# A change to a kernel

A Trainium2 kernel in Tile. Each change is traced through the code before it is run; then its result is given, and at the end why.

## The inputs

From the reference program:

~~~python
D_MODEL = 2048
BATCH = 1
SEQ = 1024
DEPTH = 1
PLE_DIM = 256
ATTN_WIDTH = D_MODEL // 2
POOL_WIDTH = D_MODEL - ATTN_WIDTH
HEAD_DIM = 64
N_HEADS = ATTN_WIDTH // HEAD_DIM
N_KV_HEADS = max(1, N_HEADS // 8)
KV_GROUP = N_HEADS // N_KV_HEADS
WINDOW = 128
BLOCK = WINDOW
POOL_WINDOWS = (2, 4, 8, 16)
N_POOL_GROUPS = len(POOL_WINDOWS)
POOL_GROUP_DIM = POOL_WIDTH // N_POOL_GROUPS
REL_BUCKETS = 32
REL_MAX_DIST = 128
LN_EPS = 1e-5
DEEPNORM_ALPHA = (2.0 * DEPTH) ** 0.25
DEEPNORM_BETA = (8.0 * DEPTH) ** -0.25
Q_COLS = N_HEADS * HEAD_DIM
KV_COLS = N_KV_HEADS * HEAD_DIM
SPLIT_SIZES = (Q_COLS, KV_COLS, KV_COLS, ATTN_WIDTH, POOL_WIDTH, POOL_WIDTH)
SPLIT_POINTS = tuple(int(c) for c in np.cumsum(SPLIT_SIZES)[:-1])
IN_COLS = int(sum(SPLIT_SIZES))
kernel_name = "hymba_swa_sink_pool_deepnorm"
_drawn_inputs = setup_inputs
def setup_inputs(seed: int = 0) -> dict:
    key = jax.random.key(seed)
    ks = jax.random.split(key, 14)
    f32 = jnp.float32
    x = jax.random.normal(ks[0], (BATCH, SEQ, D_MODEL), f32)
    p = jax.random.normal(ks[1], (DEPTH, BATCH, SEQ, PLE_DIM), f32)
    w_in = jax.random.normal(ks[2], (DEPTH, D_MODEL, IN_COLS), f32) * D_MODEL ** -0.5
    b_in = jax.random.normal(ks[3], (DEPTH, IN_COLS), f32) * 0.02
    w_out = jax.random.normal(ks[4], (DEPTH, D_MODEL, D_MODEL), f32) * (D_MODEL ** -0.5 * DEEPNORM_BETA)
    attn_sinks = jax.random.normal(ks[5], (DEPTH, N_HEADS), f32) * 0.5
    rel_bias = jax.random.normal(ks[6], (REL_BUCKETS, N_HEADS), f32) * 0.1
    w_pool = jax.random.normal(ks[7], (DEPTH, N_POOL_GROUPS, POOL_GROUP_DIM, POOL_GROUP_DIM), f32) * POOL_GROUP_DIM ** -0.5
    pool_scale = 1.0 + 0.1 * jax.random.normal(ks[8], (DEPTH, POOL_WIDTH), f32)
    w_ple = jax.random.normal(ks[9], (DEPTH, PLE_DIM, D_MODEL), f32) * PLE_DIM ** -0.5
    w_gate_ple = jax.random.normal(ks[10], (DEPTH, D_MODEL, D_MODEL), f32) * D_MODEL ** -0.5
    ln_gain = 1.0 + 0.02 * jax.random.normal(ks[11], (DEPTH, D_MODEL), f32)
    ln_bias = 0.02 * jax.random.normal(ks[12], (DEPTH, D_MODEL), f32)
    return {"x": x, "p": p, "w_in": w_in, "b_in": b_in, "w_out": w_out,
            "attn_sinks": attn_sinks, "rel_bias": rel_bias, "w_pool": w_pool,
            "pool_scale": pool_scale, "w_ple": w_ple, "w_gate_ple": w_gate_ple,
            "ln_gain": ln_gain, "ln_bias": ln_bias}
def setup_inputs(seed=0):
    import zlib
    import numpy as np
    out = dict(_drawn_inputs(seed))
    spreads = {}
    factors = {'b_in': 8.0,
     'attn_sinks': 61.315,
     'rel_bias': 26.333,
     'pool_scale': 3.58,
     'ln_gain': 8.44,
     'ln_bias': 8.442}
    for name, (base, spread) in spreads.items():
        noise = np.random.default_rng([zlib.crc32(name.encode()), seed]).standard_normal(out[name].shape)
        drawn = base * np.exp(spread * noise) if base else spread * noise
        out[name] = __import__('jax').numpy.asarray(drawn.astype(out[name].dtype))
    for name, factor in factors.items():
        out[name] = (out[name] * factor).astype(out[name].dtype)
    return out
~~~

## The kernel

This version passes the check below. Parts that the changes do not touch are left out, as marked.

~~~python
from contextlib import ExitStack
import numpy as np
import concourse.bass as bass
import concourse.tile as tile
from concourse import mybir
from concourse.masks import make_identity
F32 = mybir.dt.float32
F32R = mybir.dt.float32r
AF = mybir.ActivationFunctionType
ALU = mybir.AluOpType
PSUM = bass.MemoryType.PSUM
DRAM = bass.MemoryType.DRAM
P = 128
T = 512
H = 4 * P
D = 2048
NB = 16
ALPHA = 2.0 ** 0.25
EPS = 1e-5
NEG = -1e30
Q0, KB, VB, GA0, U0, GP0 = 0, 8, 9, 10, 18, 26
C_BIN, C_PS, C_G, C_B, C_SINK, C_HEAD, C_N = 0, 34, 42, 58, 74, 138, 202
UNITS = {"p1": "b11", "p2": "b21", "p6": "t2", "p5": "t1", "p7": "t3", "p3": "b22", "p4": "t4"}
ALONE = ("p1", "p2", "p6", "p5", "p7", "p3", "p4")
BESIDE = ("p1", "p2", "p5", "p6", "p7", "p3", "p4")
PLAIN = ("a11", "a12", "a21", "a22")
BANKS = ("qa", "qb"), ("qa", "qb"), ("sc", "sc")
F1, F2 = 768, 256
RAWS = 5
EARLY = (0, 1, 6, 7)
class Job:
    def __init__(self, w, b0, b1, half, first, done, tokens=2 * T, plain=False, ahead=None):
        self.ahead, self.filled, self.mean, self.wait = ahead, False, False, 4
        self.w, self.b, self.half, self.first, self.done = w, (b0, b1), half, first, done
        self.tokens, self.plain = tokens, plain
class Layer:
    def __init__(self, ctx, tc, x, p, win, wgate, wout, wple, wpool, cst, rel, out):
# ... lines 38 to 54 left out
        self.cst = self.fix.tile([P, C_N], F32, name="cst")
# ... lines 56 to 62 left out
    def pool(self, n, b, ctx=None, **k):
        return (ctx or self.ctx).enter_context(self.tc.tile_pool(name=n, bufs=b, **k))
    def work_pool(self, n, b, ctx):
        return self.pool(n, b, ctx, side="right", reuse_waits="tile")
    def name(self, s):
        self.n += 1
        return f"{s}_{self.n}"
    def tile(self, pool, shape, tag, dt=F32, **k):
        return pool.tile(list(shape), dt, name=self.name(tag), tag=tag, **k)
    def slot(self, dt=F32):
        return self.tile(self.slots, [P, self.slot_n], "s", dt)
    def extra(self, dt=F32):
        return self.tile(self.extras, [P, T], "e", dt)
    def bank(self, tag, bufs, shape=(P, T)):
        return self.tile(self.ps, shape, tag, bufs=bufs)
    def scratch(self, s):
        n = self.name(s)
        return self.dram.tile([P, 2 * T], F32, name=n, tag=n)
    def c(self, i, n=1):
        return self.cst[:, i : i + n]
    def tt(self, out, a, b, op, eng=None):
        return (eng or self.nc.vector).tensor_tensor(out=out, in0=a, in1=b, op=op)
    def ident_act(self, out, a, bias=0.0, scale=1.0):
        self.nc.scalar.activation(out, a, AF.Identity, bias=bias, scale=scale)
    def lo(self, out, a, hi):
        return self.tt(out, a, hi.bitcast(F32), ALU.subtract)
    def mark(self, engine, ins):
        self.latest[engine] = ins.ins
        return ins
    def load(self, out, src):
        self.nc.sync.dma_start(out=out, in_=src)
        return out
    def aside(self, out, src):
        self.nc.gpsimd.dma_start(out=out, in_=src)
    def fetch(self, src, extra=False):
        s = self.extra() if extra else self.slot()
        return self.load(s[:, : src.shape[-1]], src)
    def split(self, src, extra=False):
        n = src.shape[-1]
        hi, lo = ((self.extra if extra else self.slot)(F32R)[:, :n] for _ in range(2))
        self.nc.scalar.copy(out=hi, in_=src)
        self.lo(lo, src, hi)
        return hi, lo
    def after(self, n, fn):
        self.todo.setdefault(self.clock + n, []).append(fn)
    def tick(self):
        self.clock += 1
        for fn in self.todo.pop(self.clock, []):
            fn()
    def later(self, n, fn):
        def run():
            with ExitStack() as ctx:
                for ins in self.latest.values():
                    ctx.enter_context(self.tc.issue_after(ins))
                fn()
        self.after(n, run)
    def drain(self):
        while self.todo:
            self.tick()
    def mm3(self, ps, w, x, start, stop):
        (wh, wl), (xh, xl) = w, x
        mm = self.nc.tensor.matmul
        mm(ps, wh, xh, start=start, stop=False, skip_group_check=True)
        mm(ps, wh, xl, start=False, stop=False, skip_group_check=True)
        return mm(ps, wl, xh, start=False, stop=stop, skip_group_check=True)
    def add(self, *jobs):
        order = PLAIN if jobs[0].plain else ALONE if len(jobs) == 1 else BESIDE
        self.groups.append((jobs, order))
        self.seq += [(j, o) for o in order for j in jobs]
    def feed_raw(self, until=None):
        while self.to_feed:
            job, i = self.to_feed[0]
            if self.ring[-RAWS] not in self.freed and (until is None or (until, 1) in self.ring):
                return
            self.to_feed.pop(0)
            t = self.tile(self.rp, [P, 2 * H], "raw")
            self.raw.setdefault(job, []).append(t)
            self.load(t, job.w[job.b[i], job.half])
            self.ring.append((job, i))
    def three_sums(self, job):
        r0, r1 = self.raw[job]
        a11, a21, a22 = r0[:, :H], r1[:, :H], r1[:, H:]
        s1 = self.s1[job] = self.tile(self.sp, [P, H], "s1")
        self.tt(s1, a21, a22, ALU.add)
        self.tt(a21, a11, a21, ALU.subtract)
        self.tt(a11, s1, a11, ALU.subtract)
    def make_unit(self, i):
# ... lines 150 to 158 left out
        if o in ("p5", "p6"):
            if job not in self.s1:
                self.three_sums(job)
            if job not in self.all_sums:
                self.all_sums.add(job)
                L.tt(a12, a12, a11, ALU.subtract)
        src = {"p1": a11, "p2": a12, "p5": self.s1.get(job), "p6": a11, "p7": a21, "p3": a12, "p4": a22,
               "a11": a11, "a12": a12, "a21": a21, "a22": a22}[o]
        hi, lo = self.tile(self.wp, [P, H], "wh", F32R), self.tile(self.wp, [P, H], "wl", F32R)
        self.unit_latest = [self.copy(hi, src).ins, L.lo(lo, src, hi).ins]
        behind.close()
        self.unit[i] = (hi, lo)
        if o in ("p3", "a12", "p4", "a22"):
            self.freed.add((job, int(o in ("p4", "a22"))))
    def units_to(self, n):
        while self.n_split < min(n, len(self.seq)):
            self.make_unit(self.n_split)
            self.n_split += 1
    def take(self):
        i = self.n_used
        self.n_used += 1
        self.units_to(i + 4)
        return self.unit.pop(i)
    def split_unit(self, u, src):
        hi, lo = self.x_set[u] = tuple(self.tile(self.xp[u], [P, 4, self.F], f"{u}{s}", F32R) for s in "hl")
        i = 0
        for r in src:
            cast = self.split_part(u, i, r)
            i += r.shape[1] if len(r.shape) == 3 else 1
        return cast if src else None
    def split_part(self, u, i, r):
        h, l = (t[:, i : i + r.shape[1]] if len(r.shape) == 3 else t[:, i] for t in self.x_set[u])
        cast = self.copy(h, r)
        self.lo(l, r, h)
        return cast
    def two(self):
        return self.tile(self.twos, [P, 2, self.F], "two")
    def set_from(self, get, F, keep=None, first=None, by=None):
        nc = self.nc
        r = {}
        def fetch(u, part=None):
            h, k = int(u[2]) - 1, 2 * (int(u[1]) - 1)
            if not part:
                r[u] = [self.two() for _ in range(2)]
            for i, t in enumerate(r[u]):
                src = get(h, k + i)
                if part is None:
                    (by or (nc.sync if first else nc.scalar)).dma_start(out=t, in_=src)
                elif i == 0 and part < 2:
                    self.load(t[:, part], src[:, part])
                elif i == 1 and part == 2:
                    self.load(t, src)
        def sub(u, a, b, place):
            out = []
            for k in range(2):
                o = r[place][k] if place else self.two()
                self.tt(o, r[a][k], r[b][k], ALU.subtract)
                if keep:
                    self.load(keep[u][k], o)
                out.append(o)
            r[u] = out
        split = lambda u: self.split_unit(u, r[u])
        def begin():
            self.F = F
            if first:
                first(fetch, r)
                return
            for i, u in enumerate(("b11", "b21", "b12", "b22")):
                self.later(1 + 2 * i, lambda u=u: fetch(u))
        def s0():
            if not first:
                split("b11")
        def s1():
            cast = split("b21")
            if first:
                self.gather_behind.append(cast.ins)
            sub("t1", "b12", "b11", "b11")
        def s2():
            split("t1")
            sub("t2", "b22", "t1", None if keep else "t1")
        def s3():
            split("t2")
            sub("t3", "b22", "b12", "b12")
        def s4():
            split("t3")
            sub("t4", "b21", "t2", "b21")
        return [begin, s0, s1, s2, s3, s4, lambda: split("b22"), lambda: split("t4")]
    def set_kept(self, get, keep):
        r = {}
        def fetch(i):
            if i < 7:
                u = UNITS[BESIDE[i]]
                h, k = int(u[2:] or 1) - 1, 2 * (int(u[1]) - 1)
                r[u] = []
                for n in range(2):
                    src = keep[u][n] if u in keep else get(h, k + n)
                    r[u] += [self.fetch(src[:, m]) for m in range(2)]
        def step(i):
            u = UNITS[BESIDE[i]]
            self.split_unit(u, r.pop(u))
            fetch(i + 2)
        def begin():
            self.F = T
            fetch(0)
            fetch(1)
        return [begin] + [lambda i=i: step(i) for i in range(7)]
    def pool_sums(self, i, m, keep):
        at = [(4 + i, 0), (4 + i, 1), (6 + i, 0), (6 + i, 1)]
        r = []
        def make():
            b11, b12, b21, b22 = r
            self.tt(b11, b12, b11, ALU.subtract)
            self.tt(b12, b22, b12, ALU.subtract)
            self.tt(b22, b22, b11, ALU.subtract)
            self.tt(b21, b21, b22, ALU.subtract)
            for u, t in (("t1", b11), ("t3", b12), ("t2", b22), ("t4", b21)):
                self.aside(keep[u][i][:, m], t)
        self.after(2, lambda: r.extend(self.fetch(self.cc[k][:, m, h * T : h * T + T]) for k, h in at))
        self.later(4, make)
    def set_by_twos(self, get, keep):
        r = {}
        def fetch(i):
            if i < 7:
                u = UNITS[BESIDE[i]]
                h, k = int(u[2:] or 1) - 1, 2 * (int(u[1]) - 1)
                r[u] = [self.load(self.two(), keep[u][n] if u in keep else get(h, k + n)) for n in range(2)]
        def step(i):
            u = UNITS[BESIDE[i]]
            self.split_unit(u, r.pop(u))
            fetch(i + 3)
        def begin():
            self.F = T
            fetch(0)
            self.after(3, lambda: fetch(1))
            self.after(6, lambda: fetch(2))
        return [begin] + [lambda i=i: step(i) for i in range(7)]
    def gather(self, dst, ps, first):
        if first:
            with ExitStack() as behind:
                if self.gather_behind:
                    behind.enter_context(self.tc.issue_after(self.gather_behind.pop()))
                self.mark("ACT", self.nc.scalar.copy(out=dst, in_=ps))
        else:
            self.mark("DVE", self.tt(dst, dst, ps, ALU.add))
    def add_to(self, dst, ps, first):
        self.gather(dst, ps, False)
    def finished(self, job, i, t):
        if job.first is None or job.filled:
            job.done(job.b[i], t)
            return
        self.nc.gpsimd.dma_start(out=t, in_=job.first(job.b[i]), accum_op=ALU.add)
        if job.ahead:
            job.ahead(job.b[i])
        self.later(job.wait, lambda: job.done(job.b[i], t))
    def run_group(self, g, steps=(), then=None, before=None):
        jobs, order = self.groups[g]
        st = {}
        for i, job in enumerate(jobs):
            st[job] = dict(tags=BANKS[i], out=[self.new_part(b) for b in job.b], filled=job.filled)
        for step in steps[:1]:
            step()
        for i, o in enumerate(order):
            if before:
                before(i, 0)
            for step in steps[i + 1 : i + 2]:
                step()
            for n, job in enumerate(jobs):
                if before and n:
                    before(i, n)
                self.product(job, o, st[job])
                self.feed_raw()
                self.tick()
            if then:
                then(i)
    def product(self, job, o, s):
# ... lines 334 to 342 left out
        with self.in_turn("PE"):
            for k in range(4):
                f = slice(k * P, (k + 1) * P)
                mm = self.mm3(ps, (wh[:, f], wl[:, f]), (xh[:, k], xl[:, k]), k == 0 and o in s, k == 3 and mean is None)
        if self.turn.get("PE"):
# ... lines 348 to 366 left out
    def run_plain(self, g):
        nc = self.nc
        (job,), order = self.groups[g]
        for i in range(2):
            ps = self.bank(BANKS[0][i], 2)[:, :F2]
            final = job.mean and i
            for u in range(2):
                wh, wl = self.take()
                for k in range(4):
                    f = slice(k * P, (k + 1) * P)
                    mm = self.mm3(ps, (wh[:, f], wl[:, f]), self.x_plain(4 * u + k), u + k == 0, False)
                if final and not u:
                    t = self.new_part(job.b[i])
                    nc.tensor.matmul(ps, self.ident, t, start=False, stop=False, skip_group_check=True)
                if u:
                    mm = self.less_mean(ps, F1)
                self.mark("PE", mm)
                self.feed_raw()
                if u and final:
                    job.done(job.b[i], ps)
                    nc.vector.tensor_copy(out=t, in_=ps)
                elif u:
                    t = self.new_part(job.b[i])
                    self.add_to(t, ps, False)
                    job.done(job.b[i], t)
                self.tick()
    def k_build(self, g, src):
        nc = self.nc
        s, o = slice(64 * g, 64 * g + 64), slice(64 - 64 * g, 128 - 64 * g)
        if not self.kk:
            self.kk = [self.tile(self.kv, [P, 2 * T], f"k{i}", F32R) for i in "hl"]
        for h in range(2):
            kf = src[h]
            self.ident_act(kf[s], kf[s], self.c(C_BIN + KB)[s])
            kh, kl = (t[:, h * T : h * T + T] for t in self.kk)
            for d in (s, o):
                nc.scalar.copy(out=kh[d], in_=kf[s])
            for d in (s, o):
                self.lo(kl[d], kf[s], kh[s])
    def v_build(self, g, src):
        nc = self.nc
        def build(h):
            vf = src[h]
            ps = self.bank(*((("tr", 1), ("sc", 2))[g and not h]), (P, 4, 2, 64))
            for i in range(4):
                nc.tensor.transpose(ps[:, i].rearrange("p g d -> p (g d)"), vf[:, i * P : (i + 1) * P], self.ident)
            v = self.vv[h] = self.tile(self.kv, [P, 4, P], f"v{h}", F32R)
            nc.scalar.copy(out=v[:, :, 0:64], in_=ps[:, :, g])
            self.lo(v[:, :, 64:128], ps[:, :, g], v[:, :, 0:64])
        for h in src:
            self.ident_act(src[h], src[h], self.c(C_BIN + VB))
            self.after(2 + h * (g == 0), lambda h=h: build(h))
    def queries(self, j, c):
        self.ident_act(c, c, self.b8[:, j : j + 1], 0.125)
        self.load(self.qd[j], c.rearrange("p h t -> p (h t)"))
    def heads(self, h, j):
        nc, g = self.nc, j // 4
        st = self.tile(self.sm, [P, 64], "st")
        mx, neg, sk, den, rec = (st[:, 8 * i : 8 * i + 8] for i in range(5))
        rq, qs, sc, pt, pv, pre, bias = [], [], {}, {}, {}, [], []
        def begin():
            rq.append(self.fetch(self.qd[j][:, h * T : h * T + T]))
            bias.append(self.slot()[:, :T].rearrange("p (e k) -> p e k", e=2))
            self.load(bias[0], self.rel[j])
        def split():
            q = rq[0]
            qs.extend([self.slot(F32R), self.slot(F32R)])
            a, b = slice(0, 64), slice(64, 128)
            nc.scalar.copy(out=qs[0][a, :T], in_=q[a, :T])
            self.lo(qs[0][b, :T], q[a, :T], qs[0][a, :T])
            nc.scalar.copy(out=qs[1][b, :T], in_=q[b, :T])
            self.lo(qs[1][a, :T], q[b, :T], qs[1][b, :T])
        def k0(bq):
            return P if h == 0 and bq == 0 else 0
# ... lines 441 to 453 left out
        def shift(bq):
            f = slice(2 * bq, 2 * bq + 4)
            nc.vector.tensor_scalar(out=neg[:, f], in0=mx[:, f], scalar1=-1.0, scalar2=None, op0=ALU.mult)
            self.tt(sk[:, f], self.c(C_SINK + 8 * j + 2 * bq, 4), neg[:, f], ALU.add)
            nc.scalar.activation(sk[:, f], sk[:, f], AF.Exp)
        def softmax(bq):
            z, h2 = k0(bq), slice(2 * bq, 2 * bq + 2)
            for e in range(2):
                i = 2 * bq + e
                nc.scalar.activation(sc[bq][:, e, z:], sc[bq][:, e, z:], AF.Exp, bias=neg[:, i : i + 1],
                                     accum_out=den[:, i : i + 1])
            self.tt(den[:, h2], den[:, h2], sk[:, h2], ALU.add)
            nc.vector.reciprocal(out=rec[:, h2], in_=den[:, h2])
            old, cur = sc[bq][:, :, 0:P], sc[bq][:, :, P:]
            if z == 0:
                self.tt(cur, old, cur, ALU.add, nc.gpsimd)
        def share(bq):
            cur = sc[bq][:, :, P:]
            for e in range(2):
                i = 2 * bq + e
                nc.scalar.activation(cur[:, e], cur[:, e], AF.Copy, scale=rec[:, i : i + 1])
# ... lines 475 to 525 left out
    def gate_ahead(self, j):
        self.got["ga", j] = [self.fetch(self.pre[j][:, h * T : h * T + T]) for h in range(2)]
    def gate_attn(self, j, c):
        nc = self.nc
        nc.scalar.activation(c, c, AF.Silu, bias=self.c(C_BIN + GA0 + j))
        for h, pre in enumerate(self.got.pop(("ga", j))):
            self.tt(c[:, h], pre, c[:, h], ALU.mult)
        self.aside(self.cc[j // 2][:, j % 2], c.rearrange("p h t -> p (h t)"))
    def gate_pool(self, j, c):
        nc = self.nc
        nc.scalar.activation(c, c, AF.Silu, bias=self.c(C_BIN + GP0 + j))
        self.load(self.sgp[j], c.rearrange("p h t -> p (h t)"))
# ... lines 538 to 583 left out
    def in_turn(self, eng):
        ctx = ExitStack()
        if self.turn.get(eng):
            ctx.enter_context(self.tc.issue_after(self.turn[eng]))
        return ctx
    def copy(self, out, a):
        with self.in_turn("ACT"):
            ins = self.nc.scalar.copy(out=out, in_=a)
        if self.turn.get("ACT"):
            self.turn["ACT"] = ins.ins
        return ins
    def ple_load(self, i):
        self.ple_raw[i] = self.load(self.two(), self.wple[i].rearrange("p (b t) -> p b t", b=2))
    def ple_inputs(self):
        first = self.ple_raw[0] = self.two()
        w = self.wple[0].rearrange("p (b t) -> p b t", b=2)
        self.load(first[:, 0], w[:, 0])
        p = [self.two() for _ in range(2)]
        for h in range(2):
            for k in range(2):
                self.load(p[h][:, k], self.p[h][:, k])
        self.load(first[:, 1], w[:, 1])
        return p
    def ple_begin(self, p):
        part = lambda u, s, dt: self.tile(self.xp[u], [P, 4, T], f"{u}{s}", dt)
# ... lines 609 to 613 left out
        for h in range(2):
            for k in range(2):
                hi, lo = (t[:, 2 * h + k] for t in self.ple_p)
                self.nc.scalar.copy(out=hi, in_=p[h][:, k])
                self.lo(lo, p[h][:, k], hi)
        self.ple_split(1)
    def ple_split(self, n):
        i = EARLY[n]
        raw = self.ple_raw[i // 2][:, i % 2]
        hi, lo = (t[:, n] for t in self.ple_w)
        self.nc.scalar.copy(out=hi, in_=raw)
        self.lo(lo, raw, hi)
    def ple_half(self, n, h, tags):
# ... lines 627 to 634 left out
        for b in range(2):
            out = self.copy(self.ple_out[(2 * n + b) % 4][:, h], ps[b])
        if not n:
            self.turn["ACT"] = out.ins
# ... lines 639 to 641 left out
    def embed_in(self, r=None):
        if not r:
            r = []
            for i in range(4):
                self.after(1 + 2 * i, lambda i=i: r.append(self.fetch(self.p[i // 2][:, i % 2])))
            self.later(9, lambda: self.embed_in(r))
            return
        self.pp = {}
        for h in range(2):
            for k in range(2):
                r_ = r[2 * h + k]
                hi, lo = ((self.extra if 4 * h + 2 * k + i < 6 else self.slot)(F32R)[:, :T] for i in range(2))
                self.nc.scalar.copy(out=hi, in_=r_)
                self.lo(lo, r_, hi)
                self.pp[h, k] = (hi, lo)
    def embed_w(self, i):
        def make(r):
            self.we[i] = [t.rearrange("p (b k m) -> p b k m", b=2, k=2) for t in self.split(r)]
        if i not in EARLY:
            r = self.fetch(self.wple[i // 2][:, (i % 2) * T : (i % 2) * T + T])
            self.later(2, lambda: make(r))
    def embed(self, j, c):
        nc = self.nc
        nc.scalar.activation(c, c, AF.Sigmoid)
        x = self.got.pop(("x", j))
        ple = self.got.pop(("ple", j), None)
        def rest(h):
            if ple:
                ps = ple[h]
            else:
                ps = self.bank("sc", 2)
                for k in range(2):
                    self.mm3(ps, tuple(t[:, j % 2, k] for t in self.we[j // 2]), self.pp[h, k], k == 0, k == 1)
            self.tt(c[:, h], c[:, h], ps, ALU.mult)
            nc.vector.scalar_tensor_tensor(out=c[:, h], in0=x[h], scalar=ALPHA, in1=c[:, h], op0=ALU.mult, op1=ALU.add)
            if h:
                self.load(self.r[j], c.rearrange("p h t -> p (h t)"))
        for h in range(2):
            self.later(1 + 2 * (j % 2) + h, lambda h=h: rest(h))
        if j % 2 and not ple:
            self.after(1, lambda: self.embed_w(j // 2 + 1))
    def embed_ahead(self, j):
        self.got["x", j] = [self.fetch(self.xb(h, j)) for h in range(2)]
        if j // 2 in EARLY:
            self.got["ple", j] = [self.fetch(self.ple[j][:, h * T : h * T + T]) for h in range(2)]
    def xb(self, h, k):
        return self.x[h, k // 2][:, k % 2]
    def centre_weights(self, at, by):
        nc = self.nc
        cells = [(b, h) for b in range(NB) for h in range(2)]
        sums = self.fix.tile([P, 8, NB], F32, name="wsum")
        mean = self.fix.tile([P, 8], F32, name="wmean")
        now = []
        def fetch(b, h):
            now.append(self.load(self.tile(self.cw, [P, H], "cw"), self.wout[b, 0][:, h * H : h * H + H]))
        def add_up(b, h):
            k = now.pop().rearrange("p (k m) -> p k m", k=4)
            nc.vector.reduce_sum(sums[:, 4 * h : 4 * h + 4, b : b + 1], k, axis=mybir.AxisListType.X)
        def take_mean():
            nc.vector.reduce_sum(mean.rearrange("p (k b) -> p k b", b=1), sums, axis=mybir.AxisListType.X)
            nc.vector.tensor_scalar(out=mean, in0=mean, scalar1=1.0 / D, scalar2=None, op0=ALU.mult)
        def centre(b, h):
            w = now.pop()
            k = w.rearrange("p (k m) -> p k m", k=4)
            m = mean[:, 4 * h : 4 * h + 4].rearrange("p (k m) -> p k m", m=1).broadcast_to([P, 4, P])
            self.tt(k, k, m, ALU.subtract)
            self.load(self.wc[b, 0][:, h * H : h * H + H], w)
        for step in (add_up, centre):
            for c in cells:
                self.after(at, lambda c=c: fetch(*c))
                self.later(at + 2, lambda c=c, step=step: step(*c))
                at += by if step is centre and c[0] % 3 else 2
            if step is add_up:
                self.later(at + 1, take_mean)
                at += 2
    def mean_to_subtract(self, total, w, cut):
        nc = self.nc
        nc.gpsimd.memset(w.bitcast(F32), 1.0 / 64)
        self.norm_spread(dict(cut=cut), total, self.ones, total, -1.0 / D)
        h = F1 // 2
        step = self.one["new"]("q")[:, :h]
        self.tt(step, total[:, h:F1], total[:, :h], ALU.subtract)
        self.z, self.w64, self.total = {}, w, total
        a, b = slice(0, 64), slice(64, P)
        zs = [self.tile(self.twos, [P, 2, h], "two", F32R).rearrange("p h t -> p (h t)") for _ in range(2)]
        hi = self.one["new"]("hi")
        for at, src in ((0, total[:, :h]), (h, step), (F1, total[:, F1:])):
            n = src.shape[-1]
            z = self.z[at] = zs[at // F1][:, at % F1 : at % F1 + n]
            nc.scalar.copy(out=hi[b, :n], in_=src[b])
            nc.scalar.copy(out=z[a], in_=src[a])
            self.tt(z[b], src[b], hi[b, :n].bitcast(F32), ALU.subtract)
    def less_mean(self, ps, k):
        return self.nc.tensor.matmul(ps, self.w64, self.z[k], start=False, stop=True, skip_group_check=True)
    def norm_begin(self, n, at, new):
        return dict(n=n, at=at, new=new, d={}, parts=[], cut=[(i, min(i + T, n)) for i in range(0, n, T)])
    def norm_square(self, L, j, d, wait=1):
        L["d"][j] = d
        last = len(L["d"]) == NB
        q = L["new"]("sq" if not L["parts"] else "q")
        self.nc.scalar.activation(q, d, AF.Square)
        if not L["parts"] or (last and not L["at"] == 0):
            L["parts"].append(q)
        else:
            self.later(wait, lambda: self.tt(L["parts"][0], L["parts"][0], q, ALU.add))
    def norm_sums(self, sums, a, first, last):
        for b in range(a.shape[-1] // P):
            self.nc.tensor.matmul(sums[:, b : b + 1], a[:, b * P : (b + 1) * P], self.ones[:, 0:1], start=first and b == 0, stop=last,
                                  skip_group_check=True)
    def norm_spread(self, L, out, w, src, scale=1.0):
        for i, e in L["cut"]:
            ps = self.bank("sc", 2)[:, : e - i]
            self.nc.tensor.matmul(ps, w, src[:, i:e], start=True, stop=True)
            self.nc.scalar.activation(out[:, i:e], ps, AF.Copy, scale=scale)
    def norm_scale(self, L, wait=0):
        nc, n = self.nc, L["n"] // P
        st = self.tile(self.sm, [P, 64], "st")
        var, rstd = st[:, :n], st[:, 32 : 32 + n]
        sums = self.bank("pv", 1, (P, 16))
        for i, a in enumerate(L["parts"]):
            self.norm_sums(sums, a, i == 0, i == len(L["parts"]) - 1)
        nc.vector.tensor_scalar(out=var, in0=sums[:, :n], scalar1=1.0 / D, scalar2=EPS, op0=ALU.mult, op1=ALU.add)
        self.tt(rstd, var, self.mhalf[:, :n], ALU.pow, nc.gpsimd)
        dg = L["new"]("dg")
        if wait:
            for b in range(n):
                f = slice(b * P, b * P + P)
                nc.scalar.activation(dg[:, f], self.ident, AF.Copy, scale=rstd[:, b : b + 1])
        else:
            each = [t.broadcast_to([P, n, P]) for t in (self.ident.rearrange("p (b t) -> p b t", b=1), rstd.rearrange("p (b t) -> p b t", t=1))]
            self.tt(dg[:, : n * P].rearrange("p (b t) -> p b t", b=n), *each, ALU.mult)
        if wait:
            L["a"] = L["parts"][0]
            self.later(wait, lambda: self.norm_spread(L, L["a"], self.ones, dg))
        else:
            L["a"] = self.bank("sc", 2)[:, : L["n"]]
            nc.tensor.matmul(L["a"], self.ones, dg[:, : L["n"]], start=True, stop=True)
    def norm_out(self, L, j):
        d = L["d"].pop(j)
        self.tt(d, d, L["a"], ALU.mult)
        self.ident_act(d, d, self.c(C_B + j), self.c(C_G + j))
        for i, e in L["cut"]:
            h, f = divmod(L["at"] + i, T)
            (self.aside if j < NB - 2 else self.load)(self.out[h, j][:, f : f + e - i], d[:, i:e])
    def norm_out_two(self, L, j, d, other):
        n = L["n"]
        a = L["a"].rearrange("p (o t) -> p o t", o=1).broadcast_to([P, 2, n])
        self.tt(d, d, a, ALU.mult)
        for i, by in enumerate((None, other)):
            g, b = self.c(C_G + j + i), self.c(C_B + j + i)
            if by:
                by.tensor_scalar(out=d[:, i], in0=d[:, i], scalar1=g, scalar2=b, op0=ALU.mult, op1=ALU.add)
            else:
                self.ident_act(d[:, i], d[:, i], b, g)
        h, f = divmod(L["at"], T)
        self.load(self.out[h, j : j + 2, :, f : f + n].rearrange("j p t -> p j t"), d)
    def run(self):
        nc, tc, fix = self.nc, self.tc, self.fix
        self.cw = self.pool("cw", 1)
        warm = self.tile(self.cw, [P, H], "cw", F32R)[:, :256]
        nc.vector.memset(warm.bitcast(F32), 0.0)
        wps = self.bank("tr", 1)[:, :256]
        for i in range(14):
            nc.tensor.matmul(wps, warm[:, :P], warm, start=True, stop=True)
        hid = [self.scratch("h") for _ in range(34)]
        gat = [self.scratch("g") for _ in range(NB)]
        self.qd = [self.scratch("q") for _ in range(8)]
        self.pre = [self.scratch("pre") for _ in range(8)]
        self.sgp = [self.scratch("sgp") for _ in range(8)]
        self.r = [self.scratch("r") for _ in range(NB)]
        self.ple = [self.scratch("ple") for _ in range(NB)]
        self.ple_raw, self.turn = {}, {}
        kvd = {b: self.scratch("kv") for b in (KB, VB)}
        co = [self.scratch("co") for _ in range(NB)]
        self.wc = {(b, 0): self.scratch("wc") for b in range(NB)}
        self.cc = [self.dram.tile([P, 2, 2 * T], F32, name=f"cc{i}", tag=f"cc{i}") for i in range(8)]
        kept = {u: [self.dram.tile([P, 2, T], F32, name=f"{u}{k}", tag=f"{u}{k}") for k in range(2)] for u in ("t1", "t2", "t3", "t4")}
        kept_pool = {u: [self.dram.tile([P, 2, T], F32, name=f"p{u}{k}", tag=f"p{u}{k}") for k in range(2)] for u in ("t1", "t2", "t3", "t4")}
        self.got = {}
        self.diff, self.we, self.kk, self.vv, self.x_set = {}, {}, {}, {}, {}
        win, wgate, wout = self.win, self.wgate, self.wout
        pairs = lambda b, n: [(b + 2 * i, b + 2 * i + 1) for i in range(n)]
        flat = lambda c: c.rearrange("p h t -> p (h t)")
# ... lines 825 to 827 left out
        ga, gp, u = ([(win, *p) for p in pairs(b, 4)] for b in (GA0, GP0, U0))
        rest = [gp[0], u[0], gp[3], u[3], gp[2], u[2], u[1], gp[1]] + [(wgate, *p) for p in pairs(0, 8)] + ga
        def keep(where):
            return lambda b, c: self.load(where[b], flat(c))
        def kept_part(where):
            return lambda b: halves(where[b])
        def finish(b, c):
            if b in (KB, VB):
                self.aside(kvd[b], flat(c))
            else:
                self.queries(b - Q0, c)
        def consume(w):
            def done(b, c):
                if w is wgate:
                    self.embed(b, c)
                elif b >= GP0:
                    self.gate_pool(b - GP0, c)
                elif b >= U0:
                    self.pool_u(b - U0, c)
                else:
                    self.gate_attn(b - GA0, c)
            return done
        def jobs(todo, half, first, done, tokens=2 * T, ahead=None):
            return [Job(w, b0, b1, half, first(w), done(w), tokens, ahead=ahead) for w, b0, b1 in todo]
        s1 = jobs(qkv, 0, lambda w: None, lambda w: keep(hid))
        s2 = jobs(qkv, 1, lambda w: kept_part(hid), lambda w: finish)
        s2 += jobs(rest, 1, lambda w: None, lambda w: keep(store(w)))
        s3 = jobs(rest, 0, lambda w: kept_part(store(w)), consume)
        for j in s3:
            j.wait = 3 if j in s3[-2:] else 4
# ... lines 858 to 864 left out
        for j in s5[-2:]:
            j.filled = True
        s6 = [Job(w, b0, b1, 0, None, lambda b, c: self.second_done(b, c), F2, plain=True) for w, b0, b1 in centred]
        s6[-1].mean = True
        for j in s4[-2:]:
            j.wait = 6
        self.add(*s1[:3])
        self.add(*s1[3:])
        for s in (s2, s3, s4, s5):
            self.add(*s[:2])
            for j in s[2:-2]:
                self.add(j)
            self.add(*s[-2:])
        for j in s6:
            self.add(j)
        n2, n3, n4, n5 = (len(s) - 2 for s in (s2, s3, s4, s5))
        operand, self.xp = {}, {}
        for o in reversed(BESIDE):
            u = UNITS[o]
            operand[u] = ExitStack()
            self.xp[u] = self.pool(f"x_{u}", 1, operand[u], reuse_waits="tile")
        parts, work, over = ExitStack(), ExitStack(), ExitStack()
        pp = self.work_pool("p", 5, parts)
        p1 = self.work_pool("p1", 1, work)
        six = 5 * [pp] + [p1]
        def part_of_six(b):
            six.append(six.pop(0))
            return self.tile(six[-1], [P, 2, T], "part")
        self.new_part = part_of_six
# ... lines 894 to 896 left out
        for job in s1[:3]:
            self.raw[job] = [self.tile(self.rp if job is not s1[2] or i else r1, [P, 2 * H], "raw") for i in range(2)]
# ... lines 899 to 901 left out
        def piece(job, t, f):
            self.load(self.raw[job][t][:, f], job.w[job.b[t], job.half][:, f])
        lo, up, all_ = slice(0, H), slice(H, 2 * H), slice(0, 2 * H)
        def first(fetch, r):
            ple_p = self.ple_inputs()
            fetch("b11", 0)
            piece(s1[0], 0, lo)
            fetch("b11", 1)
            fetch("b11", 2)
            piece(s1[1], 0, lo)
            piece(s1[2], 0, lo)
            piece(s1[0], 1, all_)
            piece(s1[0], 0, up)
            fetch("b21")
            piece(s1[1], 0, up)
            piece(s1[2], 0, up)
# ... lines 918 to 925 left out
            self.ple_half(0, 1, (("qa", 2), ("qa", 2)))
            a, b = r["b11"]
            self.split_unit("b11", [])
            self.split_part("b11", 0, a[:, 0])
            self.units_to(1)
            self.split_part("b11", 1, a[:, 1])
            self.ple_half(1, 0, (("qb", 2), ("qb", 2)))
            self.split_part("b11", 2, b)
            self.units_to(2)
            self.ple_half(1, 1, (("tr", 1), ("pv", 1)))
            self.units_to(3)
            self.turn.pop("ACT")
            self.three_sums(s1[0])
            self.units_to(4)
# ... lines 940 to 942 left out
        def early(*at):
            if at in turn:
                self.ple_half(*turn[at], (("tr", 1), ("pv", 1)))
            elif at == (1, 0):
                self.ple_split(2)
                self.ple_split(3)
        self.run_group(0, steps, before=early)
        self.turn.clear()
        self.ident = fix.tile([P, P], F32, name="ident")
        make_identity(nc, self.ident)
        self.ones = fix.tile([P, P], F32, name="ones")
        nc.gpsimd.memset(self.ones, 1.0)
        self.mhalf = fix.tile([P, 8], F32, name="mhalf")
        nc.gpsimd.memset(self.mhalf, -0.5)
        self.b8 = fix.tile([P, 8], F32, name="b8")
        nc.gpsimd.tensor_scalar(out=self.b8, in0=self.c(C_BIN, 8), scalar1=0.125, scalar2=1.0, op0=ALU.mult, op1=ALU.mult)
        begin, *steps = self.set_from(xs[1], T)
        begin()
# ... lines 961 to 965 left out
        self.new_part = lambda b: self.tile(pp, [P, 2, T], "part")
        self.slots = self.work_pool("slots", 16, work)
        self.kv = self.work_pool("kv", 1, over)
        def build_kv(b, build, group, halves=(0, 1)):
            src = {h: self.slot()[:, :T] for h in halves}
            for h in halves:
                self.aside(src[h], kvd[b][:, h * T : h * T + T])
            self.later(2, lambda: build(group, src))
        t = 9
        self.after(5, lambda: build_kv(KB, self.k_build, 0))
        self.after(6, lambda: build_kv(VB, self.v_build, 0))
        for i in range(16):
            self.after(t - 2 + 9 * i, lambda i=i: self.heads(i % 2, i // 2))
        self.after(t + 63 + 8, lambda: build_kv(KB, self.k_build, 1))
        for h in range(2):
            self.after(t + 63 + 17 + 7 * h, lambda h=h: build_kv(VB, self.v_build, 1, (h,)))
        self.centre_weights(8, 3)
        begin, *steps = self.set_kept(xs[0], kept)
# ... lines 984 to 989 left out
        for i in range(n3):
# ... lines 991 to 994 left out
            if self.groups[g + i + 1][0][0].b[0] == 4 and i < n3 - 2:
                self.after(5, self.embed_in)
                self.after(7, lambda: self.embed_w(2))
            if i == n3 - 2:
                over.close()
# ... lines 1000 to 1004 left out
                for b in s3[-4].b:
                    self.after(1, lambda b=b: self.gate_ahead(b - GA0))
                pooled()
                for n, step in enumerate(make_pooled):
                    self.after(10 + 3 * n, step)
                for n, b in enumerate(b for j in s3[-2:] for b in j.b):
                    self.after(14 + 2 * n, lambda b=b: self.gate_ahead(b - GA0))
            first = self.groups[g + i][0][0]
            if first.w is wgate and first.b[0] in (4, 6, 8, 10):
                self.pool_sums(*divmod(first.b[0] // 2 - 2, 2), kept_pool)
            self.run_group(g + i, () if i else steps)
        g += n3
        half = F1 // 2
        attended, *make_attended = self.set_from(lambda h, k: self.cc[k][:, :, h * half : h * half + half], half)
        csum = []
        p6 = []
        def part_of(b):
            pool = pp
            if p6:
                p6.append(p6.pop(0))
                pool = p6[-1]
            return self.tile(pool, [P, 2, T], "part")
        self.new_part = part_of
        def co_done(b, c):
            self.aside(co[b], flat(c))
            if b == 0:
                csum.append(self.tile(d0, [P, 2 * T], "csum", bufs=1))
                nc.scalar.copy(out=csum[0], in_=flat(c))
            else:
                self.tt(csum[0], csum[0], flat(c), ALU.add)
        self.co_done = co_done
        tail = ExitStack()
        def renew(i):
            u = UNITS[BESIDE[i]]
            operand[u].close()
            self.xp[u] = self.work_pool(f"y_{u}", 1, tail)
            make_attended[i]()
        for i in range(n4):
            if i == 1:
                work.close()
                work = ExitStack()
                self.twos = self.work_pool("twos2", 8, work)
                p6.extend(5 * [pp] + [self.work_pool("p6", 1, work)])
                d0 = self.work_pool("d0", 4, work)
            if i == n4 - 2:
                attended()
            self.run_group(g + i, then=renew if i == n4 - 1 else None)
        g += n4
        pool = lambda n, b: self.pool(n, b, tail, reuse_waits="tile")
        lns, d2 = pool("ln", 1), pool("d2", 6)
        filled, turn = {}, []
        def new_d(b):
            if b in filled:
                return filled[b]
            i = len(turn)
            turn.append(b)
            if i < 4 or i >= 10:
                return self.tile(d0 if i < 4 else d2, [P, 2, half], "d")
            return flat(part_of(b))[:, :F1].rearrange("p (h t) -> p h t", h=2)
        for b in range(4):
            filled[b] = self.tile(d2, [P, 2, half], "d")
        for b in filled:
            self.after(20 + 2 * b, lambda b=b: self.load(flat(filled[b]), co[b][:, :F1]))
        rest_x = []
        for k in range(4):
            self.after(30 + 2 * k, lambda k=k: rest_x.append(self.load(self.two()[:, :, :F2], self.cc[k][:, :, F1:])))
        w64 = self.tile(d0, [P, P], "w64", F32R, bufs=1)
        self.later(9, lambda: self.mean_to_subtract(csum[0], w64, [(0, T), (T, 2 * T)]))
        self.new_part = new_d
        one = self.one = self.norm_begin(F1, 0, lambda kind: self.tile(lns, [P, F1], "sq" if kind == "sq" else "q", F32R if kind == "hi" else F32,
                                                                       bufs=1 if kind == "sq" else 2))
        def first_done(b, c):
            if 4 <= b < 8:
                self.tt(flat(c), flat(c), csum[0][:, :F1], ALU.add)
            self.norm_square(one, b, flat(c))
        self.first_done = first_done
        for i in range(n5):
            self.run_group(g + i)
        g += n5
        hi, lo = ([self.tile(self.xp[u], [P, 4, half], f"{u}{s}", F32R).rearrange("p k t -> p (k t)") for u in ("b11", "b21")] for s in "hl")
        for k in range(4):
            r = rest_x[k]
            f = slice((k % 2) * 2 * F2, (k % 2) * 2 * F2 + 2 * F2)
            h, l = (t[k // 2][:, f].rearrange("p (k t) -> p k t", k=2) for t in (hi, lo))
            nc.scalar.copy(out=h, in_=r)
            self.lo(l, r, h)
        self.x_plain = lambda k: tuple(t[k // 4][:, (k % 4) * F2 : (k % 4) * F2 + F2] for t in (hi, lo))
        cells, self.cells = [], []
        def cell():
            if not cells:
                u = ("t1h", "t1l", "t2h", "t2l")[cell.n]
                t = self.tile(self.xp[u[:2]], [P, 4, half], u).rearrange("p k t -> p (k t)")
                self.cells.append(t)
                cells.extend(t[:, i * F2 : i * F2 + F2] for i in range(6))
                cell.n += 1
            return cells.pop(0)
        cell.n = 0
        d256 = [cell() for _ in range(NB)]
        pair = [self.cells[i // 6][:, i % 6 * F2 : (i % 6 + 2) * F2].rearrange("p (j t) -> p j t", j=2) for i in range(0, NB, 2)]
        for b, t in enumerate(d256):
            self.aside(t, co[b][:, F1:])
        self.new_part = lambda b: d256[b]
        qs = [cell() for _ in range(4)]
        def new(kind):
            if kind == "q":
                qs.append(qs.pop(0))
                return qs[-1]
            return cell()
        two = self.norm_begin(F2, F1, new)
        self.second_done = lambda b, c: self.norm_square(two, b, c)
        self.later(3, lambda: self.norm_scale(one, 2))
        for j in range(NB):
            self.later(6 + 18 * j // 16, lambda j=j: self.norm_out(one, j))
        for i in range(8):
            self.run_plain(g + i)
        self.drain()
        self.norm_scale(two)
        for i, d in enumerate(pair):
            self.norm_out_two(two, 2 * i, d, nc.gpsimd)
        tail.close()
        work.close()
        parts.close()
def _bucket(d):
    large = 16 + (np.log(np.float32(max(d, 1)) / np.float32(16)) / np.float32(np.log(8.0)) * np.float32(16)).astype(np.int32)
    return d if d < 16 else min(int(large), 31)
def _blocks(w):
    return np.ascontiguousarray(w.reshape(2, 8, P, -1, P).transpose(3, 0, 2, 1, 4)).reshape(-1, 2, P, 1024)
def _layout(x, p, w_in, b_in, w_out, attn_sinks, rel_bias, w_pool, pool_scale, w_ple, w_gate_ple, ln_gain, ln_bias):
    a = {}
    a["x"] = x[0].reshape(2, T, 8, 2, P).transpose(0, 2, 4, 3, 1)
    a["p"] = p[0, 0].reshape(2, T, 2, P).transpose(0, 3, 2, 1)
    a["win"] = _blocks(w_in[0])
    a["wgate"] = _blocks(w_gate_ple[0])
    a["wout"] = _blocks(w_out[0])
    a["wple"] = w_ple[0].reshape(2, P, 4, 4, P).transpose(2, 1, 3, 0, 4).reshape(4, P, 1024)
    a["wpool"] = w_pool[0].reshape(2, 2, 2, P, 256).transpose(0, 3, 1, 2, 4).reshape(2, P, 1024)
    head = np.ones((4, 16), np.float32)
    for g in range(4):
        w = 2 << g
        head[g, : w - 1] = [w / (t + 1) for t in range(w - 1)]
    sinks = np.broadcast_to(attn_sinks[0].reshape(8, 1, 2), (8, 4, 2)).reshape(1, 64)
    a["cst"] = np.concatenate([
        b_in[0].reshape(-1, P).T, pool_scale[0].reshape(-1, P).T, ln_gain[0].reshape(-1, P).T,
        ln_bias[0].reshape(-1, P).T, np.broadcast_to(sinks, (P, 64)), np.broadcast_to(head.reshape(1, 64), (P, 64))], axis=1)
    row = np.full((16, 383), NEG, np.float32)
    row[:, 128:256] = rel_bias[[_bucket(d) for d in range(127, -1, -1)]].T
    rel = np.stack([row[:, 127 - q : 383 - q] for q in range(P)])
    a["rel"] = rel.reshape(P, 8, 2, 256).transpose(1, 0, 2, 3)
    return {k: np.ascontiguousarray(v) for k, v in a.items()}
def build(nc, tc, a, out):
    with ExitStack() as ctx:
        Layer(ctx, tc, a["x"], a["p"], a["win"], a["wgate"], a["wout"], a["wple"], a["wpool"], a["cst"], a["rel"], out).run()
def kernel(**inputs):
    import concourse.bacc as _bacc
    from concourse.bass_utils import run_bass_kernel_spmd as _run
    arrays = _layout(**{k: np.asarray(v) for k, v in inputs.items()})
    nc = _bacc.Bacc("TRN2", target_bir_lowering=False, num_devices=1, dynamic_dma_scratch_size=1024)
    a = {k: nc.dram_tensor(f"in_{k}", v.shape, F32, kind="ExternalInput").ap() for k, v in arrays.items()}
    out = nc.dram_tensor("out_0", (2, NB, P, T), F32, kind="ExternalOutput").ap()
    with tile.TileContext(nc) as tc:
        build(nc, tc, a, out)
    r = _run(nc, [{f"in_{k}": v for k, v in arrays.items()}], core_ids=[0])
    o = r.results[0]["out_0"]
    return np.ascontiguousarray(o.transpose(0, 3, 1, 2)).reshape(1, 1024, D)
~~~

## The check

Each version is built for the chip and then run in the instruction-level simulator with its race detector on. The run must end, and the outputs must be finite and agree with the reference within bounds. A version can fail by a data race, a semaphore race, a deadlock, NaN or inf, wrong values, a read of memory that it has not written, or a refusal by the build. The simulator fills memory that was never written with NaN and refuses most reads of bytes that still belong to an earlier tile. Tile gives a tile its slot at its first write; tiles of one tag take their slots in the order in which the code first writes them, while other ready work may be reordered; a deadlock over slots is found when the kernel is built. The race detector takes semaphore waits and drains, with what follows from them, as order. Queue order serves between TensorE's matmuls and transposes, except in the row-tile case below; on another engine it does not order a compute instruction's write after an earlier compute instruction's read, whatever the distance. It also counts as data races, when nothing orders them, two engines on one PSUM bank and 32-partition quadrant, reads included; two matmuls from different row tiles of one tiling mode into one bank and quadrant; and two Pool instructions in which different Q7 cores both read or both write the same 16 partitions, the cores being counted from each operand's start partition. A wait on an engine's compute instruction covers its earlier compute instructions. Most reads of SBUF or PSUM bytes last written under another tensor's name are refused, padding included.

## Change 1, to the kernel above

~~~diff
--- before.py
+++ after.py
@@ -255,8 +255,15 @@
                     r[u] += [self.fetch(src[:, m]) for m in range(2)]
         def step(i):
             u = UNITS[BESIDE[i]]
-            self.split_unit(u, r.pop(u))
-            fetch(i + 2)
+            pieces = r.pop(u)
+            self.split_unit(u, [])
+            for n in range(2):
+                self.split_part(u, n, pieces[n])
+            def rest():
+                for n in range(2, 4):
+                    self.split_part(u, n, pieces[n])
+                fetch(i + 2)
+            self.after(1, rest)
         def begin():
             self.F = T
             fetch(0)
@@ -779,7 +786,10 @@
     def norm_out(self, L, j):
         d = L["d"].pop(j)
         self.tt(d, d, L["a"], ALU.mult)
-        self.ident_act(d, d, self.c(C_B + j), self.c(C_G + j))
+        if j % 2:
+            self.nc.gpsimd.tensor_scalar(out=d, in0=d, scalar1=self.c(C_G + j), scalar2=self.c(C_B + j), op0=ALU.mult, op1=ALU.add)
+        else:
+            self.ident_act(d, d, self.c(C_B + j), self.c(C_G + j))
         for i, e in L["cut"]:
             h, f = divmod(L["at"] + i, T)
             (self.aside if j < NB - 2 else self.load)(self.out[h, j][:, f : f + e - i], d[:, i:e])
@@ -1078,16 +1088,22 @@
                 self.tt(flat(c), flat(c), csum[0][:, :F1], ALU.add)
             self.norm_square(one, b, flat(c))
         self.first_done = first_done
+        hi, lo = [], []
+        def last_operand(k):
+            if k % 2 == 0:
+                for t, s in ((hi, "h"), (lo, "l")):
+                    u = ("b11", "b21")[k // 2]
+                    t.append(self.tile(self.xp[u], [P, 4, half], f"{u}{s}", F32R).rearrange("p k t -> p (k t)"))
+            f = slice((k % 2) * 2 * F2, (k % 2) * 2 * F2 + 2 * F2)
+            h, l = (t[k // 2][:, f].rearrange("p (k t) -> p k t", k=2) for t in (hi, lo))
+            nc.scalar.copy(out=h, in_=rest_x[k])
+            self.lo(l, rest_x[k], h)
         for i in range(n5):
+            if i == n5 - 1:
+                for k in range(4):
+                    self.later(5 + 2 * k, lambda k=k: last_operand(k))
             self.run_group(g + i)
         g += n5
-        hi, lo = ([self.tile(self.xp[u], [P, 4, half], f"{u}{s}", F32R).rearrange("p k t -> p (k t)") for u in ("b11", "b21")] for s in "hl")
-        for k in range(4):
-            r = rest_x[k]
-            f = slice((k % 2) * 2 * F2, (k % 2) * 2 * F2 + 2 * F2)
-            h, l = (t[k // 2][:, f].rearrange("p (k t) -> p k t", k=2) for t in (hi, lo))
-            nc.scalar.copy(out=h, in_=r)
-            self.lo(l, r, h)
         self.x_plain = lambda k: tuple(t[k // 4][:, (k % 4) * F2 : (k % 4) * F2 + F2] for t in (hi, lo))
         cells, self.cells = [], []
         def cell():
@@ -1112,9 +1128,9 @@
             return cell()
         two = self.norm_begin(F2, F1, new)
         self.second_done = lambda b, c: self.norm_square(two, b, c)
-        self.later(3, lambda: self.norm_scale(one, 2))
+        self.later(3, lambda: self.norm_scale(one, 3))
         for j in range(NB):
-            self.later(6 + 18 * j // 16, lambda j=j: self.norm_out(one, j))
+            self.later(7 + 17 * j // 16, lambda j=j: self.norm_out(one, j))
         for i in range(8):
             self.run_plain(g + i)
         self.drain()
~~~

### Trace

1. The diff, hunk by hunk.
 - `set_kept.step`: `self.split_unit(u, r.pop(u))` becomes an empty `split_unit(u, [])`, two `split_part` calls for pieces 0 and 1, and a `rest` put off by `self.after(1, rest)` that does pieces 2 and 3 and `fetch(i + 2)`. It touches the `xp[u]` tiles `{u}h`/`{u}l` of shape [P, 4, T], and the slots tag "s".
 - `norm_out`: for odd j the ScalarE affine becomes a Pool `tensor_scalar` on `d`, with two [P, 1] scalars from `cst`.
 - Last operand: the split of `rest_x` into `hi, lo` moves from after the s5 groups into four delayed calls inside the last s5 group. Tags are `b11h`, `b11l`, `b21h`, `b21l`, in the y_ pools.
 - Norm timing: `norm_scale(one, 2)` becomes 3, and `norm_out` starts at 7 instead of 6.

2. Hunk 1, what the pieces are. `r[u]` holds four fetched slots: for n = 0, 1 and m = 0, 1. With an empty source, `split_unit` allocates both tiles, assigns them to `self.x_set[u]`, loops over nothing, and returns `cast if src else None`, so the unbound `cast` is never read. `split_part(u, n, pieces[n])` sees a two-dimensional piece and takes `t[:, n]`. Indices 0 to 3 are covered once `rest` has run, so the arithmetic is right.

3. Hunk 1, when `rest` runs. `after(1, fn)` stores fn at `self.clock + 1`. `tick` raises the clock and then runs that list. So `rest` is emitted at the next `self.tick()`, and not before. The question is whether every product that reads `x_set[u]` comes after that tick.

4. A middle trip first. Take the first s3 group. `for s in (s2, s3, s4, s5): self.add(*s[:2])` makes it a pair, so its order is `BESIDE` and each i has two products and two ticks. At i = 2, `steps[3:4]` is `step(3)`, writing pieces 0 and 1 of operand 3. Product (2, job 0) follows, then a tick that emits `rest` for operand 3, then product (2, job 1) and a tick. Product (3, job 0) comes later and finds all four pieces. A middle trip is complete.

 The prefetch also holds there: `rest` of step i calls `fetch(i + 2)` at the first of the two ticks of that trip, and `step(i + 2)` pops it two trips on.

5. The last trip: at i = 5, `steps[6:7]` is `step(6)`, with its `rest` at the tick after product (5, job 0). Operand 6 is read at i = 6. At i = 6, `steps[7:8]` is empty. `fetch(8)` is stopped by `if i < 7`. This end is sound.

6. The first trip. `begin, *steps = self.set_kept(xs[0], kept)` leaves seven steps, and the s3 loop calls `self.run_group(g + i, () if i else steps)`. In `run_group`:
 - `for step in steps[:1]: step()` runs `step(0)`. u = UNITS["p1"] = "b11". New b11h and b11l tiles are taken, and only `[:, 0]` and `[:, 1]` of each are written. `rest` is queued for clock + 1.
 - The loop enters i = 0 with `before` None. `steps[1:2]` runs `step(1)`: u = UNITS["p2"] = "b21", pieces 0 and 1, with its `rest` also at clock + 1.
 - `self.product(job, "p1", st[job])` is emitted with no tick since `step(0)`.
 - Only then come `self.feed_raw()` and `self.tick()`, which emit both `rest` functions.

 So operand 0 has one trip less of lead than the others. In the old text `step(0)` split all four pieces on the spot, which is why the same place in `run_group` was complete.

7. Does product (0, job 0) read the missing pieces? Its printed core is `for k in range(4): ... self.mm3(ps, (wh[:, f], wl[:, f]), (xh[:, k], xl[:, k]), ...)`. At k = 2 it reads `xh[:, 2]` and `xl[:, 2]`, and at k = 3 the last pair. The lookup of xh and xl lies in unseen lines of `product`. The operand for "p1" is the unit "b11", whose `x_set` entry `step(0)` has just replaced with the new tiles.

8. Can Tile's ordering rescue it? Tile derives dependencies from the order in which instructions are traced. The writes of pieces 2 and 3 are traced after the matmuls that read them, so they become writes after a read. The matmul has no earlier writer of those bytes in this tile. The xp pool for b11 has bufs 1, so the new b11h occupies bytes that the earlier b11h of the preceding operand set held. Bytes [:, 2:4] of 512 fp32 columns each still carry that earlier tile's data under its name. The simulator refuses such a read.

9. Could the unseen lines around 984 to 989 avoid it? They follow the creation of `steps` and precede the s3 loop. They would have to tick between `step(0)` and the first product, or replace the head of the list. A call of `steps[0]` in advance without a replacement would make `run_group` call it again, and `r.pop("b11")` would raise a KeyError even in the passing code. Between `steps[:1]` and the product, `run_group` is printed in full and has no tick. A substituted head remains possible but has no trace: seven steps match seven operands exactly.

10. Hunk 2. The Pool `tensor_scalar` has `d` in SBUF and scalars from `self.cst` in SBUF. It stays off PSUM, which the Trainium skill bars to GpSimd. `d` and its [P, 1] scalars share partitions, and the VectorE multiply before and the DMA after go through Tile's tracked dependencies on `d`. Nothing fails here.

11. Hunk 3. The last s5 group is a pair, so it has 14 ticks. `later(5 + 2 * k)` gives ticks 5, 7, 9 and 11. Under `BESIDE`, b11 is read at ticks 1 and 2 and b21 at 3 and 4. New b11 tiles at tick 5 and b21 tiles at tick 9 come after the last readers are traced, so the slots can be released. `rest_x` was loaded by delayed calls at 30 to 36 from the start of s5, which holds several earlier groups. `hi` and `lo` are filled before `self.x_plain` is used. The earlier `lo` slice was consumed by `first`, which has already run.

12. Hunk 4. `norm_scale` runs at tick 3, its `norm_spread` at tick 6, and the first `norm_out` at 7. The last is 7 + 17 * 15 // 16 = 22, the same as 6 + 18 * 15 // 16 = 22. `L["a"]` is therefore spread before it is read.

13. Weighing. Hunks 2 to 4 close. In hunk 1 the first product of the first s3 group is traced before pieces 2 and 3 of b11 exist, and no schedule can undo that, because their writes, traced later, are ordered after the read. The expected first failure is a matmul read of bytes that still belong to the earlier b11 tile. If it went undetected, the values would be wrong, but the refusal comes first. The remaining doubt is the unseen lines before the s3 loop.

Verdict before the run: it reads memory that it has not written, or goes out of bounds (chance of passing: 7 in 100).

### Result

The version read memory that it had not written, or went out of bounds.

~~~text
RuntimeError: Attempt to read data for sbuf tensor b11h_1423_7151 (id: 1058) accessed memory that's potentially conflicting with
  - b11h_326_1273 (line 71, 
~~~

## Trying a fix

Steps 6 and 8 found this fault. `b11h_1423_7151` is the new tile from `step(0)`; `b11h_326`, likely the s2 operand's, is the earlier one in its bytes. The message is cut after "(line 71, ". The repair must write all four pieces of operand 0 before the first product.

~~~diff
--- before.py
+++ after.py
@@ -264,5 +264,8 @@
                     self.split_part(u, n, pieces[n])
                 fetch(i + 2)
-            self.after(1, rest)
+            if i:
+                self.after(1, rest)
+            else:
+                rest()
         def begin():
             self.F = T
~~~

`step(0)` now writes pieces 2 and 3 and calls `fetch(2)` on the spot, before product (0, job 0). Steps 1 to 6 keep the split in two parts, each completed by a tick before its operand's product. No tile is added, and `fetch(2)` comes where it did before the change. The doubt left is in the delayed fetches among the slots of `heads`, and in the later hunks, which the failing run never reached. Chance of passing: 87 in 100.

The patched version passed the check.

The run confirms the cause: with `rest()` called inside `step(0)`, the refusal is gone and the check passes; the patched version was not run on a chip. The patch cures the fault. It gives up the deferral of half the split and of the fetch for operand 0 alone; operands 1 to 6 keep it. That the earlier tile is the s2 operand's remains likely, since the set-up of that group is partly left out. No run tested the other hunks alone.

## Why change 1 failed

The rule that decides the case comes from Tile: it derives dependencies from the order in which instructions are traced, so a write traced after its reader cannot be waited for. Before the change the whole `split_unit` call inside `step(0)` protected the first product, because all four pieces were traced before the group's loop began.

On a chip the matmul would multiply half of its operand from old data and give wrong sums (not run).

The trace in hindsight. The right cause was reached. Steps 6 and 8 decided it, and both hold. Steps 7 and 9 rested on left-out lines of `product` and on those before the s3 loop; the results settle the doubt of step 9. Step 11's "several earlier groups" rests on the unprinted length of s5. The changes of steps 10 to 12 stand in the patched version, and its pass closes them for the simulator only.

To carry over. When part of a step's writes is deferred to the next tick, run the first trip by hand: a step called just before the loop has no tick between it and the first read, though every later step has one.
